# A change to a kernel

A Trainium2 kernel in Tile. Each change is traced through the code before it is run; then its result is given, and at the end why.

## The inputs

From the reference program:

~~~python
D_MODEL = 1024
BATCH = 1
SEQ = 256
DEPTH = 1
CHUNK = 64
Q_BLOCK = 128
EPS = 1e-6
MLA_HEADS = 8
MLA_NOPE = 64
MLA_ROPE = 32
MLA_QK = MLA_NOPE + MLA_ROPE
MLA_V = 64
MLA_Q_LORA = 384
MLA_KV_LORA = 256
ROPE_THETA = 10000.0
DIFF_HEADS = 4
DIFF_HEAD_DIM = 64
DIFF_V = 2 * DIFF_HEAD_DIM
REL_BUCKETS = 32
REL_MAX_DIST = 128
MIX_WIDTH = MLA_HEADS * MLA_V + DIFF_HEADS * DIFF_V
IN_WIDTHS = (MLA_Q_LORA, MLA_KV_LORA, MLA_ROPE,
             DIFF_HEADS * 2 * DIFF_HEAD_DIM, DIFF_HEADS * 2 * DIFF_HEAD_DIM, DIFF_HEADS * DIFF_V)
IN_WIDTH = sum(IN_WIDTHS)
IN_SPLITS = np.cumsum(IN_WIDTHS)[:-1].tolist()
N_GROUPS = 4
EXPERTS_PER_GROUP = 4
N_EXPERTS = N_GROUPS * EXPERTS_PER_GROUP
TOP_K = 2
D_EXPERT = 512
DEPTH_2 = 2
N_META = 16
CHUNK_2 = 128
PAD = CHUNK_2 - N_META
CONV_A_WIDTH = D_MODEL
CONV_A_K = 3
SSD_HEAD_DIM = 64
SSD_HEADS = D_MODEL // SSD_HEAD_DIM
SSD_INNER = SSD_HEADS * SSD_HEAD_DIM
SSD_GROUPS = 4
SSD_STATE = 128
SSD_CONV_K = 4
RET_HEADS = 4
def setup_inputs(seed=0):
    out = dict(first_inputs(seed))
    for name, value in second_inputs(seed + 1).items():
        if name != "x":
            out[name + "_2"] = value
    return out
def setup_inputs(seed=0):
    import zlib
    import numpy as np
    out = dict(_drawn_inputs(seed))
    spreads = {}
    factors = {'mla_cq_g': 8.0,
     'mla_ckv_g': 3.457,
     'mla_q_g': 7.144,
     'mla_k_g': 6.988,
     'diff_q_g': 4.896,
     'diff_k_g': 6.652,
     'b_rg': 22.204,
     'b_re': 45.457,
     'ssd_conv_b_2': 2.92,
     'ssd_norm_2': 31.898,
     'norm_ffn_post_2': 3.184,
     'diff_subln_g': 3.257,
     'norm_mix_post_2': 2.767}
    for name, (base, spread) in spreads.items():
        noise = np.random.default_rng([zlib.crc32(name.encode()), seed]).standard_normal(out[name].shape)
        drawn = base * np.exp(spread * noise) if base else spread * noise
        out[name] = __import__('jax').numpy.asarray(drawn.astype(out[name].dtype))
    for name, factor in factors.items():
        out[name] = (out[name] * factor).astype(out[name].dtype)
    return out
~~~

## The kernel

This version passes the check below. Parts that the changes do not touch are left out, as marked.

~~~python
import math
from contextlib import ExitStack
import numpy as np
import concourse.bass as bass
import concourse.bacc as bacc
import concourse.tile as tile
from concourse import mybir
from concourse._compat import with_exitstack
from concourse.bass_utils import run_bass_kernel_spmd as _run
F32 = mybir.dt.float32
F32R = mybir.dt.float32r
BF16 = mybir.dt.bfloat16
# ... lines 13 to 15 left out
AX = mybir.AxisListType
P = 128
D = 1024
KD = D // P
SEQ = 256
META = 16
T2 = SEQ + META
EPS = 1e-6
NEG = -1e30
NEXP = 16
# ... lines 26 to 58 left out
def _consts():
# ... lines 60 to 79 left out
    s32 = np.concatenate([-np.ones(16, f32), np.ones(16, f32)])
    k_sg = np.concatenate([np.ones(64, f32), s32, s32])
# ... lines 82 to 95 left out
    stri = (p[:, None] < p[None, :]).astype(f32)
    iota = np.ascontiguousarray(np.broadcast_to(np.arange(256, dtype=f32)[None, :], (P, 256)))
    cm = [("ident", ident), ("iota", iota), ("m_st", strict), ("m_ca", causal), ("m_c", m_c)]
    c1a = [("trig", trig), ("step", _rows(step)), ("thr", thrc), ("kblk", kblk)]
    c1b = [("blk64", blk64), ("o96", o96), ("o96b", o96b), ("ysum", ysum), ("stri", stri), ("m_att", m_att), ("first4", first4)]
    pos = (112 + np.arange(T2)).astype(f32)
# ... lines 102 to 105 left out
    for h in range(4):
        lg = np.log(1.0 - 2.0 ** (-5.0 - h))
        c = np.arange(T2)
# ... lines 109 to 114 left out
def pack(i):
# ... lines 116 to 119 left out
    o["metaT"] = np.ascontiguousarray(f["meta_2"].T.reshape(KD, P, META).transpose(1, 0, 2))
# ... lines 121 to 127 left out
    for n, nm in enumerate(("lambda_q1", "lambda_k1", "lambda_q2", "lambda_k2")):
# ... lines 129 to 141 left out
    for n, part in enumerate((parta, parts)):
        o["c1" + "ab"[n]] = _pack_cols(part, C1)
        C1.update({nm: (n,) + C1[nm] for nm, _ in part})
# ... lines 145 to 148 left out
    for l in range(2):
# ... lines 150 to 160 left out
        o7 = 3 * D + D + 2048
# ... lines 162 to 168 left out
    def mix(*ws):
        return np.stack([a.reshape(D, -1, P) for a in ws], axis=2).reshape(D, -1)
# ... lines 171 to 180 left out
    gu = np.stack([f["w_gate"][0], f["w_up"][0]], axis=1).reshape(NEXP, 2, 2, 4, P, 512)
    dn = f["w_down"][0].reshape(NEXP, 1, 4, P, 2, 512).transpose(0, 1, 4, 2, 3, 5)
    gud = [gu.reshape(NEXP, 4, 4, P, 512), dn.reshape(NEXP, 2, 4, P, 512)]
    o["w_moe"] = np.ascontiguousarray(np.concatenate(gud, axis=1).transpose(0, 1, 3, 2, 4)).reshape(NEXP, 6, P, 2048)
    for l in range(2):
        w = f["w_in_2"][l]
        at = np.cumsum([0, D, D, D, D, 2 * D, 16, D, D, D, D, D, D, D, 4 * D])
        ab, ac, ax, z, xbc, _, rq, rk, rv, rg, sq, sk, sv, gt = [w[:, at[j]:at[j + 1]] for j in range(14)]
        o[f"sb{l}"] = _chunks(np.concatenate([sv, mix(sq, sk)], axis=1), 2)
        def heads(*ws):
            return np.concatenate([a.reshape(D, 4, -1) for a in ws], axis=2).reshape(D, -1)
        o[f"ret{l}"] = _chunks(np.concatenate([rv, heads(rq, rk, rg)], axis=1), 2)
        o[f"ssd{l}"] = _chunks(heads(xbc[:, :D], xbc[:, D:D + 512], xbc[:, D + 512:], z), 2)
        o[f"cv{l}"] = _chunks(mix(ac, ax, ab), 2)
        o[f"gu{l}"] = np.concatenate([
            _chunks(mix(gt[:, n * D:(n + 1) * D], f["w_branch_2"][l, n]), 2) for n in (1, 3, 0, 2)], axis=0)
# ... lines 197 to 200 left out
        for n, (a, b) in enumerate(((0, 8), (8, 16), (16, 22))):
            o[f"fo{l}_{n}"] = np.ascontiguousarray(fo[:, :, :, a:b]).reshape(4, P, 2 * (b - a) * P)
    return o
@with_exitstack
def kernel_body(ctx, tc, a, out, dbg=None):
    nc = tc.nc
    ET = mybir.EngineType
    PS = bass.MemoryType.PSUM
    const = ctx.enter_context(tc.tile_pool(name="const", bufs=1))
    wp = ctx.enter_context(tc.tile_pool(name="wp", bufs=3))
    sp = ctx.enter_context(tc.tile_pool(name="sp", bufs=3))
    hp = ctx.enter_context(tc.tile_pool(name="hp", bufs=1))
    mp = ctx.enter_context(tc.tile_pool(name="mp", bufs=1))
    act = nc.scalar.activation
    V = nc.vector
    def mm(o, l, r, start, stop):
        nc.tensor.matmul(o, l, r, start=start, stop=stop, skip_group_check=True)
    def stt(o, in0, s, in1, op0, op1):
        V.scalar_tensor_tensor(o, in0, s, in1, op0, op1)
    def show(name, ap):
        if dbg is not None and name in dbg:
            nc.sync.dma_start(dbg[name], ap)
    hm_ = {tag: hp.tile([P, KD, T2], F32, name=tag, tag=tag) for tag in ("h", "m")}
    def hold(tag):
        return hm_[tag]
    def raw_in(src, w=2048):
        raw = wp.tile([P, 2048], F32, name="raw", tag="raw")
        nc.sync.dma_start(raw[:, :w], src)
        return raw
    def split(s, n_el, pool=None):
        wh = (pool or sp).tile([P, 1024], F32R, name="wh", tag="wh")
        wl = (pool or sp).tile([P, 1024], F32R, name="wl", tag="wl")
        act(wh[:, :n_el], s, AF.Copy)
        V.tensor_sub(wl[:, :n_el], s, wh[:, :n_el].bitcast(F32))
        return wh, wl
    def wstream(src, kt, per, n, first=None):
        unit = max(1, 8 // kt)
        def units():
            for ci in range(n):
                raw = first if ci == 0 and first is not None else raw_in(src[ci], per * kt * P)
                for u in range(0, per, unit):
                    nu = min(unit, per - u)
                    n_el = nu * kt * P
                    yield nu, split(raw[:, u * kt * P:u * kt * P + n_el], n_el)
        def wk(w_, m):
            return lambda k: w_[:, (m * kt + k) * P:(m * kt + k + 1) * P]
        for nu, (wh, wl) in units():
            for m in range(nu):
                yield wk(wh, m), wk(wl, m)
    def acc_fm(ps, wh, wl, kt, xh, xl, k0=0, start=True, stop=True, cols=None):
        c = cols or slice(0, P)
        for k in range(kt):
            mm(ps, wh(k)[:, c], xh[k0 + k], start and k == 0, False)
            mm(ps, wh(k)[:, c], xl[k0 + k], False, False)
        for k in range(kt):
            mm(ps, wl(k)[:, c], xh[k0 + k], False, stop and k == kt - 1)
    def tok_rows(pss, src, per, xh, xl):
        kt = len(xh)
        for c in range(kt // per):
            raw = raw_in(src[c], per * 512)
            for u in range(per // 2):
                wh, wl = split(raw[:, u * 1024:(u + 1) * 1024], 1024)
                for i in range(2):
                    k, f = c * per + u * 2 + i, slice(i * 512, i * 512 + 512)
                    for j, ps in enumerate(pss):
                        t = slice(j * P, (j + 1) * P)
                        mm(ps, xh[k][:, t], wh[:, f], k == 0, False)
                        mm(ps, xh[k][:, t], wl[:, f], False, False)
                        mm(ps, xl[k][:, t], wh[:, f], False, k == kt - 1)
                yield
    nc.scalar.preload_act_table_set("natural_log_exp_and_others")
    ident = const.tile([P, P], F32, name="ident")
    ones = const.tile([P, P], F32, name="ones")
    nc.gpsimd.memset(ones, 1.0)
    nones = const.tile([P, P], F32, name="nones")
    nc.gpsimd.memset(nones, -1.0)
    eps = const.tile([P, 1], F32, name="eps")
    nc.gpsimd.memset(eps, EPS)
    identb = const.tile([P, P], BF16, name="identb")
    def mk_hilo(pool, tag):
        def f(src, w):
            hi = pool.tile([P, T2], F32R, name=tag, tag=tag)[:, :w]
            lo = pool.tile([P, T2], F32R, name=tag, tag=tag)[:, :w]
            act(hi, src, AF.Copy)
            V.tensor_sub(lo, src, hi.bitcast(F32))
            return hi, lo
        return f
    def mk_rstd(scr):
        def f(ps, w, n, parts=P):
            r = scr(w, parts)
            act(r, ps, AF.Ln, scale=1.0 / n, bias=eps[:parts])
            act(r, r, AF.Exp, scale=-0.5)
            return r
        return f
    def sigm(scr, ps, w, eng=None):
        e = scr(w)
        act(e, ps, AF.Exp, scale=-1.0)
        (eng or V).tensor_scalar(e, e, 1e18, 1.0, ALU.min, ALU.add)
        act(e, e, AF.Ln)
        act(e, e, AF.Exp, scale=-1.0)
        return e
    mod = mp.tile([P, 48], F32, name="mod")
    cs = mp.tile([P, 8], F32, name="cs")
    cls = []
    for l in range(2):
# ... lines 306 to 312 stand in the diff
    hm = moe.enter_context(tc.tile_pool(name="hm", bufs=1))
    def hbig(n):
        return hm.tile([P, 1024], F32R, name=f"hb{n}", tag=f"hb{n}")
    front = ExitStack()
    fp = front.enter_context(tc.tile_pool(name="fp", bufs=1))
    fs = front.enter_context(tc.tile_pool(name="fs", bufs=8))
    fw = front.enter_context(tc.tile_pool(name="fw", bufs=2))
    f2 = front.enter_context(tc.tile_pool(name="f2", bufs=4))
    ff = front.enter_context(tc.tile_pool(name="ff", bufs=6))
    fb = front.enter_context(tc.tile_pool(name="fb", bufs=4))
    fa = front.enter_context(tc.tile_pool(name="fa", bufs=2))
    pg = front.enter_context(tc.tile_pool(name="pg", bufs=2, space=PS))
    py = front.enter_context(tc.tile_pool(name="py", bufs=4, space=PS))
    pn = front.enter_context(tc.tile_pool(name="pn", bufs=1, space=PS))
    pb = front.enter_context(tc.tile_pool(name="pb", bufs=1, space=PS))
    def scr(w, parts=P):
        return fs.tile([P, 384], F32, name="s", tag="s")[:parts, :w]
    def fsc(w, parts=P):
        return ff.tile([P, SEQ], F32, name="f", tag="f")[:parts, :w]
    def keep(tag, w=SEQ, dt=F32):
        return fp.tile([P, w], dt, name=tag, tag=tag)
    def psg(w=512):
        return pg.tile([P, 512], F32, name="g", tag="g")[:, :w]
    def psy(w=512):
        return py.tile([P, 512], F32, name="y", tag="y")[:, :w]
    def psn(w=512):
        return pn.tile([P, 512], F32, name="n", tag="n")[:, :w]
    def psb(w=512):
        return pb.tile([P, 512], F32, name="b", tag="b")[:, :w]
    def khilo(tag, src, w=SEQ, big=None):
        t = keep(big or tag, 2 * w, F32R)
        hi, lo = t[:, :w], t[:, w:]
        act(hi, src, AF.Copy)
        V.tensor_sub(lo, src, hi.bitcast(F32))
        return hi, lo
    def sumsq(srcs, w, sc_, lhs=None):
        ps = psn(w)
        for n, s in enumerate(srcs):
            q = sc_(w)
            act(q, s, AF.Square)
            mm(ps, lhs if lhs is not None else ones, q, n == 0, n == len(srcs) - 1)
        return ps
    rstd_f = mk_rstd(fsc)
    rstd_s = mk_rstd(scr)
    ct, cv = mp.tile([P, 8], F32, name="ct"), mp.tile([P, 8], F32, name="cv")
# ... lines 358 to 366 left out
    def ada_load(group, ci, pool=None):
        if pool is wp:
            raw = raw_in(a["w_ada"][group * 4 + ci])
        else:
            raw = fw.tile([P, 2048], F32, name="araw", tag="araw")
            nc.sync.dma_start(raw, a["w_ada"][group * 4 + ci])
        return raw.rearrange("p (m k c) -> p m k c", m=2, k=KD)
    def ada_pe(ps, rv, ci, m, first, k0=0):
# ... lines 375 to 377 left out
    def ada_v(rv, ms=slice(0, 2), k1_=KD, fill=lambda k: None):
        accu = fa.tile([P, 2, P], F32, name="accu", tag="accu")
        V.tensor_scalar(accu[:, ms], rv[:, ms, 0], cs[:, 0:1], None, ALU.mult)
        for k in range(1, k1_):
            fill(k)
            stt(accu[:, ms], rv[:, ms, k], cs[:, k:k + 1], accu[:, ms], ALU.mult, ALU.add)
# ... lines 384 to 395 left out
    def ada_end(ps, group):
# ... lines 397 to 400 left out
        s = slice(group * 8, group * 8 + 8)
        V.tensor_tensor(mod[:, s], cp, k1("b_ada")[:, s], ALU.add)
    def ada(group, eng):
        ps = psb(P)
        held = []
        first = True
        for n, (ci, e) in enumerate(eng):
            rv = ada_load(group, ci)
            if e is None:
# ... lines 410 to 412 left out
            else:
                held.append((ci, ada_v(rv) if e is V else ada_g(rv)))
            if n < 3:
                yield
        for n, (ci, accu) in enumerate(held):
# ... lines 418 to 421 left out
    def chain(*gs):
        for g in gs:
            yield from g
    def take(g, n):
        for _ in range(n):
            next(g, None)
# ... lines 428 to 430 left out
    def k1(n):
        i, s, w = C1[n]
        return c1[i][:, s:s + w]
    late = ((0, G_), (1, None), (2, V), (3, None))
    adas = chain(*[ada(n, late) for n in range(2, 5)])
    def ada_last():
        ps = psb(P)
# ... lines 438 to 444 left out
    sh1, sc1, g1, sh2, sc2, g2 = [mcol(n) for n in range(6)]
    thr = fp.tile([P, 64], F32, name="thr")
    bias = fp.tile([P, 384, 4], F32, name="bias")
    dpart = [mp.tile([P, 16], BF16, name=f"dp{n}") for n in range(3)]
    posf = fp.tile([P, 320], F32, name="posf")
    bpss = []
    def bias_add():
        done = len(bpss) - (1 if at[1] % 32 else 0)
        for n, bps in bpss[:done]:
            o = slice(n * 128, n * 128 + 128)
            V.tensor_tensor(bias[:, o], bps, k1("m_att")[:, o].unsqueeze(2).broadcast_to([P, 128, 4]), ALU.add)
# ... lines 456 to 459 left out
    def bias_sm(n):
        for _ in range(n):
            qt, kt = tiles[at[0] // 32]
            gk = kt * 32 + at[0] % 32
            sm = fb.tile([P, P], BF16, name="sm", tag="sm", bufs=13)
# ... lines 465 to 467 left out
    def bias_mm(n):
        for _ in range(n):
# ... lines 470 to 475 left out
            for n_, d in enumerate(dpart):
# ... lines 477 to 487 left out
    reg = ExitStack()
    reg.enter_context(tc.manual_schedule(engines={ET.PE, ET.DVE, ET.Activation, ET.Pool, ET.SP}))
    nc.sync.dma_start(cv, a["cv"])
    act(ct, cv, AF.Exp, scale=-1.0)
# ... lines 492 to 502 left out
    xall = hold("h")
    nc.sync.dma_start(xall[:, :, META:], a["xT"])
    x = [xall[:, k, META:] for k in range(KD)]
    r0 = [ada_load(0, 0, wp), ada_load(0, 1), ada_load(0, 2), ada_load(0, 3, wp)]
    raw0 = raw_in(a["w_in"][0])
    nc.sync.dma_start(c1[1], a["c1b"])
    iota = const.tile([P, SEQ], F32, name="iota")
    nc.sync.dma_start(iota, a["iota"])
    for l in range(2):
        nc.sync.dma_start(cls[l], a["cl"][l])
    nc.sync.dma_start(hold("h")[:, :, :META], a["metaT"])
# ... lines 514 to 516 left out
    mm(dps, k1("step")[:32], k1("relb")[:32], True, True)
# ... lines 518 to 521 left out
    V.tensor_scalar(thr, posf[:, SEQ:], k1("thr"), None, ALU.subtract)
    tr = k1("trig")
# ... lines 524 to 528 left out
    def angles():
# ... lines 530 to 532 left out
        for c in (p1, p2, p3):
            yield stt(ang, kf, -c, ang, ALU.mult, ALU.add)
# ... lines 535 to 538 left out
    def parts():
        delta = mp.tile([P, 4], F32, name="delta")
        yield V.tensor_copy(delta, dps)
        dblk = mp.tile([P, 4, 4], F32, name="dblk")
# ... lines 543 to 635 left out
    st = chain((wp0.pop(0) for _ in range(2)), wstream(a["w_in"][1:], KD, 2, 6))
# ... lines 637 to 655 left out
        ps = psg(SEQ)
# ... lines 657 to 661 left out
    def normed(tag, ts, n, cols):
        r = rstd_f(sumsq(ts, SEQ, fsc), SEQ, n)
        hs, ls = [], []
# ... lines 665 to 672 left out
    ps = psg(SEQ)
# ... lines 674 to 694 left out
        ps = psg(SEQ)
# ... lines 696 to 704 left out
        act(r, r, AF.Ln, scale=1.0 / 96, bias=eps)
        act(r, r, AF.Exp, scale=-0.5)
# ... lines 707 to 715 left out
    for _ in tok_rows(pss, a["w_uv"], 2, ckh, ckl):
# ... lines 717 to 719 left out
    def softmax_rows(s, o, scale):
        mx = fb.tile([P, 8], F32, name="mx", tag="mx")
        cut = (slice(0, 128), slice(128, 384))
        for n, c in enumerate(cut):
            V.tensor_reduce(mx[:, n:n + 1], s[:, c], AX.X, ALU.max)
        V.tensor_scalar(mx[:, 2:4], mx[:, 0:2], -scale, None, ALU.mult)
        for n, c in enumerate(cut):
            act(o[:, c], s[:, c], AF.Exp, scale=scale, bias=mx[:, 2 + n:3 + n], accum_out=mx[:, 4 + n:5 + n])
        V.reciprocal(mx[:, 6:8], mx[:, 4:6])
        return [(c, mx[:, 6 + n:7 + n]) for n, c in enumerate(cut)]
    def pT_of(pm):
        ps = psy(384)
# ... lines 732 to 734 left out
        act(t, ps, AF.Copy)
# ... lines 736 to 739 left out
    def mla_q():
        ps = psg().rearrange("p (i t) -> p i t", i=2)
        for i in range(2):
            acc_fm(ps[:, i], *next(st2), 3, cqh, cql, start=i == 0)
        q = fs2()
        act(q, ps, AF.Square)
        sps = psn().rearrange("p (i t) -> p i t", i=2)
        for i in range(2):
            mm(sps[:, i], k1("o96b" if i else "o96"), q[:, i], i == 0, True)
        r = fs2()
        act(r, sps, AF.Ln, scale=1.0 / 96, bias=eps)
        act(r, r, AF.Exp, scale=-0.5)
        t = keep(f"qp{len(qs) // 2}", 2 * SEQ)
        tv = t.rearrange("p (i t) -> p i t", i=2)
        for i in range(2):
            stt(tv[:, i], ps[:, i], k1("qg")[:, i:i + 1], r[:, i], ALU.mult, ALU.mult)
# ... lines 756 to 767 left out
    for h in range(8):
# ... lines 769 to 773 left out
        if h % 2:
            take(dproj, 1)
        else:
            take(adas, 1)
        take(dproj if h < 2 else adas, 2 if h in (3, 5) else 1)
# ... lines 779 to 787 left out
        if h % 2:
            f = scr(SEQ)
            act(f, ops, AF.Copy)
# ... lines 791 to 793 left out
    take(dproj, 12)
    take(biases, 24)
    bias_add()
    lq = mp.tile([64, 2], F32, name="lq")
    lm = k1("lam")[:64].rearrange("p (m n) -> p m n", n=2)
    V.tensor_tensor(lq, lm[:, :, 0], lm[:, :, 1], ALU.mult)
    lps = psn(2)
    mm(lps, ones[:64], lq, True, True)
    le = mp.tile([P, 2], F32, name="le")
    act(le, lps, AF.Exp)
    nlam = mp.tile([P, 1], F32, name="nlam")
    stt(nlam, le[:, 1:2], -(0.8 - 0.6), le[:, 0:1], ALU.add, ALU.subtract)
    def diff_a(h):
        pms = []
        for m in range(2):
            r_ = slice(64 * m, 64 * m + 64)
# ... lines 810 to 813 left out
            stt(u, s, 0.125, bias[:, :, h], ALU.mult, ALU.add)
# ... lines 815 to 817 left out
    xm = hold("m")
    def o_mla():
        st = wstream(a["w_oa"], 4, 4, 2)
        for m in range(KD):
            ps = psg(SEQ)
            acc_fm(ps, *next(st), 4, cat_h, cat_l)
            stt(xm[:, m, :SEQ], ps, g1[:, m:m + 1], x[m], ALU.mult, ALU.add)
            yield
    omla = o_mla()
    alast = ada_last()
    nxt = diff_a(0)
    for h in range(4):
# ... lines 830 to 832 left out
        take(alast, (2, 1, 1, 1)[h])
        take(omla, 2)
        for n in range(2):
            c, rd = r1[n]
            V.tensor_scalar(p1_[:, c], p1_[:, c], rd, nlam, ALU.mult, ALU.mult)
            stt(p0[:, c], p0[:, c], r0[n][1], p1_[:, c], ALU.mult, ALU.add)
        t = pT_of(p0)
        o = psy(SEQ)
        vs = slice(h * P, h * P + P)
# ... lines 842 to 846 left out
        stt(f, o, k1("subln"), r, ALU.mult, ALU.mult)
        act(f, f, AF.Copy, scale=0.8)
        hi, lo = khilo(f"od{h}", f, big=f"qp{h}")
        cat_h.append(hi)
        cat_l.append(lo)
    stt(colA[:, 8:], sc2, 1.0, k1("norm2"), ALU.add, ALU.mult)
    wr = k1("wr").rearrange("p (k e) -> p k e", e=20)
# ... lines 854 to 859 left out
    cb = mp.tile([P, 20], F32, name="cb")
    V.tensor_tensor(cb, cst, k1("bias20"), ALU.add)
    st = wstream(a["w_ob"], 4, 4, 2)
    nps = psn(SEQ)
    def logits(k):
        for j in range(2):
            mm(lg[:, j], x1[k][:, j * P:(j + 1) * P], wra[:, k], False, k == KD - 1)
    def squares(q, first, last):
        mm(nps, ones, q, first, last)
        for j in range(2):
            mm(ssp[:, j:j + 1], q[:, j * P:(j + 1) * P], ones[:, 0:1], False, last)
    qs_ = scr(SEQ)
    pre, ready = [], {}
    def early(n):
        ready[0, n // 2, n % 2] = split(pre[n // 2][:, n % 2 * 1024:n % 2 * 1024 + 1024], 1024)
    def o_diff():
        two = [(psg(SEQ), next(st)) for _ in range(2)]
        for ps, (wh, wl) in two:
            acc_fm(ps, wh, wl, 3, cat_h, cat_l, k0=4, stop=False)
        for ps, (wh, wl) in two:
            acc_fm(ps, lambda k: wh(3), lambda k: wl(3), 1, cat_h, cat_l, k0=7, start=False)
            yield ps
        for m in range(2, KD):
            ps = psg(SEQ)
            acc_fm(ps, *next(st), 4, cat_h, cat_l, k0=4)
            yield ps
    for m, ps in enumerate(o_diff()):
# ... lines 887 to 889 left out
        stt(t, ps, g1[:, m:m + 1], t, ALU.mult, ALU.add)
        q = scr(SEQ) if m else qs_
        act(q, t, AF.Square)
        if 0 < m < KD - 1:
            G_.tensor_tensor(qs_, qs_, q, ALU.add)
        x1.append(t)
        show(f"x1_{m}", t)
        if m == KD - 2:
            pre.extend(raw_in(a["w_moe"][0, c]) for c in range(3))
            early(0)
            early(1)
    ht = [[hbig(2 * q + i).rearrange("p (j c) -> p j c", j=2) for i in range(2)] for q in range(2)]
    reg = ExitStack()
    reg.enter_context(tc.manual_schedule(engines={ET.PE, ET.DVE, ET.Activation, ET.Pool}))
    take(alast, 1)
# ... lines 905 to 907 left out
    rs2 = mp.tile([P, 2], F32, name="rs2")
    act(rs2, ssp, AF.Ln, scale=1.0 / D, bias=eps)
    act(rs2, rs2, AF.Exp, scale=-0.5)
    rs = rstd_s(nps, SEQ, D)
    rt = mp.tile([P, 2, 20], F32, name="rt")
    for j in range(2):
        stt(rt[:, j], lg[:, j], rs2[:, j:j + 1], cb, ALU.mult, ALU.add)
    take(alast, 1)
    def h2(k, e):
        if e == "d":
            stt(x[k], x1[k], colA[:, 8 + k:9 + k], rs, ALU.mult, ALU.mult)
            V.tensor_scalar(x[k], x[k], sh2[:, k:k + 1], None, ALU.add)
        elif e == "p":
            G_.tensor_tensor(x[k], x1[k], rs, ALU.mult)
            G_.tensor_scalar(x[k], x[k], colA[:, 8 + k:9 + k], sh2[:, k:k + 1], ALU.mult, ALU.add)
        else:
            V.tensor_tensor(x[k], x1[k], rs, ALU.mult)
            act(x[k], x[k], AF.Identity, scale=colA[:, 8 + k:9 + k], bias=sh2[:, k:k + 1])
    def ht_gen():
        for g in range(2):
            for j in range(2):
                ps = psy()
                for k in range(4):
                    nc.tensor.transpose(ps[:, k * P:(k + 1) * P], x[g * 4 + k][:, j * P:(j + 1) * P], ident)
                hi, lo = ht[0][g][:, j], ht[1][g][:, j]
                last_hi.append(act(hi, ps, AF.Copy))
                V.tensor_sub(lo, ps, hi.bitcast(F32))
                yield
    last_hi = []
    hts = ht_gen()
    w = mp.tile([P, 2, 96], F32, name="rw")
    f4 = k1("first4").unsqueeze(1)
    def b4(c):
        return c.unsqueeze(len(c.shape)).broadcast_to(list(c.shape) + [4])
    def top(src, mxc, oh, tmp, tm):
        f = f4 if len(src.shape) == 3 else f4.unsqueeze(1)
        yield V.tensor_reduce(mxc, src, AX.X, ALU.max)
        yield V.tensor_tensor(tmp, src, b4(mxc), ALU.is_equal)
        yield V.tensor_tensor(tmp, tmp, f.broadcast_to(list(src.shape)), ALU.mult)
        yield V.tensor_reduce(tm, tmp, AX.X, ALU.max)
        yield V.tensor_tensor(oh, tmp, b4(tm), ALU.is_equal)
    def grp(n):
        return w[:, :, n:n + 16].rearrange("p j (g e) -> p j g e", g=4)
    g4, e16 = rt[:, :, 0:4], rt[:, :, 4:20].rearrange("p j (g e) -> p j g e", g=4)
    gm, tm, gsum = w[:, :, 0], w[:, :, 1], w[:, :, 2]
# ... lines 953 to 998 stand in the diff
        V.tensor_tensor(oh1, oh1, b4(v1), ALU.mult)
# ... lines 1000 to 1064 stand in the diff
                for u in range(2):
                    wh, wl = early.pop((e, c0 + c, u), None) or split(raw[:, u * 1024:(u + 1) * 1024], 1024, wr_)
# ... lines 1067 to 1089 stand in the diff
                nc.tensor.transpose(ps[:, i * P:(i + 1) * P], st["sg"][:, i * P:(i + 1) * P], ident)
            st["het"] = [e1.tile([P, 4, P], F32R, name=f"het{q}", tag=f"het{q}") for q in range(2)]
            pv = ps.rearrange("p (k s) -> p k s", k=4)
# ... lines 1093 to 1182 stand in the diff
    gn = ctx.enter_context(tc.tile_pool(name="gn", bufs=16))
    ga = ctx.enter_context(tc.tile_pool(name="ga", bufs=24))
    gy = ctx.enter_context(tc.tile_pool(name="gy", bufs=32))
    NB_ = T2 - P
    bs = ctx.enter_context(tc.tile_pool(name="bs", bufs=8))
    bf = ctx.enter_context(tc.tile_pool(name="bf", bufs=6))
    vp = ctx.enter_context(tc.tile_pool(name="vp", bufs=1))
    vt = vp.tile([P, 2, 1024], F32, name="vt")
    nc.sync.dma_start(vt.rearrange("p a b -> p (a b)"), a["ssd0"][0])
    xp = ctx.enter_context(tc.tile_pool(name="xp", bufs=2))
    c2p = ctx.enter_context(tc.tile_pool(name="c2p", bufs=1))
    pg2 = ctx.enter_context(tc.tile_pool(name="pg2", bufs=3, space=PS))
    py2 = ctx.enter_context(tc.tile_pool(name="py2", bufs=4, space=PS))
    pn2 = ctx.enter_context(tc.tile_pool(name="pn2", bufs=1, space=PS))
    def gen(w=T2):
        return ga.tile([P, T2], F32, name="a", tag="a")[:, :w]
    def scr(w, parts=P):
        return bs.tile([P, T2 + NB_], F32, name="s", tag="s")[:parts, :w]
    def fsc(w, parts=P):
        return bf.tile([P, T2], F32, name="f", tag="f")[:parts, :w]
    def psg(w=512):
        return pg2.tile([P, 512], F32, name="g", tag="g")[:, :w]
    def psy(w=512):
        return py2.tile([P, 512], F32, name="y", tag="y")[:, :w]
    def psn(w=512):
        return pn2.tile([P, 512], F32, name="n", tag="n")[:, :w]
    hilo_n = mk_hilo(gn, "n")
    hilo_y = mk_hilo(gy, "y")
    hilo_a = mk_hilo(ga, "a")
    rstd_s = mk_rstd(scr)
    rstd_f = mk_rstd(fsc)
    def sumsq(srcs, w, sc_):
        ps = psn(w)
        for n, s in enumerate(srcs):
            q = sc_(w)
            act(q, s, AF.Square)
            mm(ps, ones, q, n == 0, n == len(srcs) - 1)
        return ps
    def sumsq2(srcs, w):
        qs_ = [scr(w) for _ in srcs]
        for q, s in zip(qs_, srcs):
            act(q, s, AF.Square)
        nc.gpsimd.tensor_tensor(qs_[0], qs_[0], qs_[1], ALU.add)
        ps = psn(w)
        mm(ps, ones, qs_[0], True, True)
# ... lines 1228 to 1241 left out
    KA, KB, KC = slice(0, P), slice(P, 2 * P), slice(2 * P, T2)
    NB = T2 - P
    selc = c2p.tile([48, 16], F32R, name="selc")
    def layer(l, hs, rs=None):
        first = l == 0
        q0 = 0 if first else META
        TQ = T2 - q0
        tq = slice(q0, T2)
        oB, oC, W2 = P - q0, 2 * P - q0, TQ + NB
        cl = cls[l]
        def kc(n, m=None):
            s, w = C2[n]
            return cl[:, s:s + w] if m is None else cl[:, s + m:s + m + 1]
        if rs is None:
            rs = rstd_s(sumsq(hs, T2, scr), T2, D)
        xh, xl, xt = [], [], {}
        with tc.manual_schedule(engines={ET.DVE}):
            for k in range(KD + 2):
                if k < KD:
                    xt[k] = scr(T2)
                    stt(xt[k], hs[k], kc("nmp", k), rs, ALU.mult, ALU.mult)
                    xh.append(gn.tile([P, T2], F32R, name="n", tag="n"))
                    act(xh[k], xt[k], AF.Copy)
                if k >= 2:
                    xl.append(gn.tile([P, T2], F32R, name="n", tag="n"))
                    V.tensor_sub(xl[k - 2], xt.pop(k - 2), xh[k - 2].bitcast(F32))
        xhq = [t[:, tq] for t in xh]
        xlq = [t[:, tq] for t in xl]
        def proj(st, w=T2, q=False):
            ps = psg(w)
            acc_fm(ps, *next(st), KD, xhq if q else xh, xlq if q else xl)
            return ps
        def softplus(z, w, parts=P):
            u = scr(w, parts)
            act(u, z, AF.Abs)
            act(u, u, AF.Exp, scale=-1.0)
            act(u, u, AF.Ln, bias=1.0)
            o = scr(w, parts)
            stt(o, z, 0.0, u, ALU.max, ALU.add)
            return o
        ys = {}
        gst = wstream(a[f"gu{l}"], KD, 2, 32)
        merged = []
        mg_ = hold("m")
        def gated(n):
            last = n == 2
            yh, yl = [t[0] for t in ys[n]], [t[1] for t in ys[n]]
            for m in range(KD):
                pgt = proj(gst, TQ, True)
                sg = sigm(fsc, pgt, TQ)
                yield
                pu = psg(TQ)
                acc_fm(pu, *next(gst), KD, yh, yl)
                if n == 1:
                    t = mg_[:, m, :TQ]
                    V.tensor_tensor(t, sg, pu, ALU.mult)
                    merged.append(t)
                else:
                    V.tensor_tensor(sg, sg, pu, ALU.mult)
                    V.tensor_tensor(merged[m], merged[m], sg, ALU.add)
# ... lines 1302 to 1304 left out
        wdh = mp.tile([P, KD * 16], F32R, name="wdh", tag="wdh")
        wdl = mp.tile([P, KD * 16], F32R, name="wdl", tag="wdl")
        act(wdh, kc("wdt"), AF.Copy)
        V.tensor_sub(wdl, kc("wdt"), wdh.bitcast(F32))
        ea = mp.tile([16, 1], F32, name="ea", tag="ea")
        act(ea, kc("alog")[:16], AF.Exp)
        tmS = mp.tile([P, 2, 2, 16], F32, name="tmS", tag="tmS")
        tm0 = mp.tile([16, 32], F32, name="tm0", tag="tm0")
        nac = mp.tile([P, 32], F32, name="nac", tag="nac")
        acs = mp.tile([48, T2], F32R, name="acs", tag="acs")
        M0 = mp.tile([16, 16, 16], F32, name="M0", tag="M0")
        nac0 = mp.tile([16, 16], F32, name="nac0", tag="nac0")
# ... lines 1317 to 1320 left out
        def ssd_pre():
            if first:
                act(selc, k2("selc")[:48], AF.Copy)
            nc.gpsimd.memset(acs.bitcast(F32), 0.0)
            ps = psg(T2)
            acc_fm(ps[:16], lambda k: wdh[:, k * 16:(k + 1) * 16], lambda k: wdl[:, k * 16:(k + 1) * 16], KD, xh, xl, cols=slice(0, 16))
            dtr = scr(T2, 16)
            act(dtr, ps[:16], AF.Identity, bias=kc("dtb")[:16])
            dt = softplus(dtr, T2, 16)
            aa = scr(T2, 16)
# ... lines 1331 to 1334 left out
            for s, sl in enumerate((KA, KB)):
# ... lines 1336 to 1346 left out
            mm(ps[:, 16:32], ones, ams[0], False, True)
            V.tensor_scalar(nac, ps, -1.0, None, ALU.mult)
            ps = psy(T2)
            mm(ps[:16, KA], ams[0], k2("tri"), True, False)
            mm(ps[:16, KB], ams[1], k2("tri"), False, False)
            mm(ps[:16, KB], ams[0], ones, False, False)
            mm(ps[:16, KC], a0, tri16, False, False)
            for s in range(2):
                mm(ps[:16, KC], ams[s], ones[:, :16], False, s == 1)
            act(acs[0:16], ps[:16], AF.Copy)
            V.tensor_tensor(acs[32:48], ps[:16], acs[0:16].bitcast(F32), ALU.subtract)
# ... lines 1358 to 1361 left out
            mm(ps[:16, 0:256], ones[:16, :16], rt.rearrange("p h l -> p (h l)"), True, False)
# ... lines 1363 to 1366 left out
            act(M0, M0, AF.Exp)
            yield
        st1 = wstream(a[f"ssd{l}"], KD, 2, 12, vt.rearrange("p a b -> p (a b)") if first else None)
        def conv_silu(m):
            ps = proj(st1)
            u = fsc(T2)
            act(u, ps, AF.Identity, scale=kc("cw3", m), bias=kc("cb", m))
            for s in range(1, 4):
                stt(u[:, s:], ps[:, :T2 - s], kc(f"cw{3 - s}", m), u[:, s:], ALU.mult, ALU.add)
            sg = sigm(fsc, u, T2, nc.gpsimd)
            t = gen()
            nc.gpsimd.tensor_tensor(t, sg, u, ALU.mult)
            return t
        def gate_silu(st):
            ps = proj(st, TQ, True)
            t = gen(TQ)
            sg = sigm(fsc, ps, TQ)
            V.tensor_tensor(t, sg, ps, ALU.mult)
# ... lines 1385 to 1397 left out
        def ssd_mix(g):
            hsl = slice(g * 4, g * 4 + 4)
# ... lines 1400 to 1403 left out
            for s, sl in enumerate((KA, KB)):
# ... lines 1405 to 1463 left out
        def weave(main, side):
            for _ in main:
                next(side, None)
            for _ in side:
                pass
# ... lines 1469 to 1570 left out
        for _ in sb_proj(0):
# ... lines 1572 to 1604 left out
        def ret_proj(r):
            rq = yield from rope(TQ, tq, True)
            rk = yield from rope(T2, slice(0, T2), False)
            gs = []
# ... lines 1609 to 1612 left out
        def ret_mix(r):
            rq, rk, gs = ret.pop(r)
# ... lines 1615 to 1645 left out
        for _ in v_rows(st2, evac2):
            pass
        for _ in ret_proj(0):
# ... lines 1649 to 1652 left out
        st = wstream(a[f"cv{l}"], KD, 2, 12)
# ... lines 1654 to 1703 left out
        st = wstream(a[f"wo{l}"], KD, 2, 4)
# ... lines 1705 to 1726 left out
        st = wstream(a[f"fi{l}"], KD, 2, KFF)
        ah, al = [], []
        for m in range(KFF):
# ... lines 1730 to 1733 left out
            sg = sigm(fsc, g, TQ)
# ... lines 1735 to 1752 left out
    with tc.block(schedule_with_timeline_sim=True):
        hs = layer(0, hs, rs0)
        for k in range(KD):
            show(f"l0_{k}", hs[k])
        hs = layer(1, hs)
# ... lines 1758 to 1776 left out
~~~

## The check

Each version is built for the chip and then run in the instruction-level simulator with its race detector on. The run must end, and the outputs must be finite and agree with the reference within bounds. A version can fail by a data race, a semaphore race, a deadlock, NaN or inf, wrong values, a read of memory that it has not written, or a refusal by the build. The simulator fills memory that was never written with NaN and refuses most reads of bytes that still belong to an earlier tile. Tile gives a tile its slot at its first write; tiles of one tag take their slots in the order in which the code first writes them, while other ready work may be reordered; a deadlock over slots is found when the kernel is built.

## Change 1, to the kernel above

~~~diff
--- before.py
+++ after.py
@@ -306,7 +306,7 @@
         cl = mp.tile([P, a["cl"].shape[2]], F32, name=f"cl{l}")
         cls.append(cl)
     gate = mp.tile([P, 2, 16], F32, name="gate")
-    sel = mp.tile([P, 2, 16], F32, name="sel")
+    sel = mp.tile([P, 2, 4], F32, name="sel")
     cnt = mp.tile([1, 1], I32, name="cnt")
     x1 = []
     moe = ExitStack()
@@ -953,46 +953,36 @@
     ohg, tmp, gex, te = [w[:, :, 4 + 4 * n:8 + 4 * n] for n in range(4)]
     oh1, e2, oh2, tq = [grp(20 + 16 * n) for n in range(4)]
     v1, v2 = [w[:, :, 84 + 4 * n:88 + 4 * n] for n in range(2)]
-    cg, ce = top(g4, gm, ohg, tmp, tm), top(e16, v1, oh1, tq, te)
-    for n, _ in enumerate(cg):
-        next(ce)
+    h2(6, "p")
+    h2(7, "p")
+    for n, _ in enumerate(top(g4, gm, ohg, tmp, tm)):
         if n < 4:
             h2(n, "a")
-        else:
-            h2(6, "p")
-            h2(7, "p")
-    stt(e2, oh1, -3e38, e16, ALU.mult, ALU.add)
-    ce = top(e2, v2, oh2, tq, te)
+    pp = psg(12)
+    mm(pp[:, 0:4], k1("stri"), ohg[:, 0], True, True)
+    mm(pp[:, 4:8], k1("stri"), ohg[:, 1], True, False)
+    mm(pp[:, 4:8], ones, ohg[:, 0], False, True)
+    mm(pp[:, 8:12], ones, ohg[:, 0], True, False)
+    mm(pp[:, 8:12], ones, ohg[:, 1], False, True)
     h2(4, "d")
-    take(ce, 2)
-    V.tensor_tensor(gex, g4, b4(gm), ALU.subtract)
-    act(gex, gex, AF.Exp)
+    stt(sel, pp[:, 0:8].rearrange("p (j e) -> p j e", j=2), 1.0, ohg, ALU.add, ALU.mult)
     h2(5, "d")
-    take(ce, 3)
-    both = e2
-    V.tensor_tensor(both, oh1, oh2, ALU.add)
-    V.tensor_tensor(v2, v2, v1, ALU.subtract)
-    V.tensor_reduce(gsum, gex, AX.X, ALU.add)
-    msk = mp.tile([P, 2, 16], F32, name="msk")
-    V.tensor_tensor(msk.rearrange("p j (g e) -> p j g e", g=4), b4(ohg), both, ALU.mult)
-    act(v2, v2, AF.Exp)
-    take(alast, 1)
-    take(hts, 2)
-    pp = psg(48)
-    mm(pp[:, 0:16], k1("stri"), msk[:, 0], True, True)
-    mm(pp[:, 16:32], k1("stri"), msk[:, 1], True, False)
-    mm(pp[:, 16:32], ones, msk[:, 0], False, True)
-    mm(pp[:, 32:48], ones, msk[:, 0], True, False)
-    mm(pp[:, 32:48], ones, msk[:, 1], False, True)
-    stt(sel, pp[:, 0:32].rearrange("p (j e) -> p j e", j=2), 1.0, msk, ALU.add, ALU.mult)
     V.tensor_scalar(sel, sel, -1.0, None, ALU.add)
-    V.tensor_reduce(w[0:1, 0, 0:1], pp[0:1, 32:48], AX.X, ALU.max)
+    V.tensor_reduce(w[0:1, 0, 0:1], pp[0:1, 8:12], AX.X, ALU.max)
     routed = V.tensor_copy(cnt, w[0:1, 0, 0:1])
-    take(hts, 2)
+    take(hts, 4)
     take(alast, 8)
     reg.close()
     front.close()
     def gates():
+        take(top(e16, v1, oh1, tq, te), 5)
+        stt(e2, oh1, -3e38, e16, ALU.mult, ALU.add)
+        take(top(e2, v2, oh2, tq, te), 5)
+        V.tensor_tensor(gex, g4, b4(gm), ALU.subtract)
+        act(gex, gex, AF.Exp)
+        V.tensor_tensor(v2, v2, v1, ALU.subtract)
+        act(v2, v2, AF.Exp)
+        V.tensor_reduce(gsum, gex, AX.X, ALU.add)
         stt(v1, v2, 1.0, gsum.unsqueeze(2).broadcast_to([P, 2, 4]), ALU.add, ALU.mult)
         V.reciprocal(v1, v1)
         V.tensor_tensor(v2, v2, v1, ALU.mult)
@@ -1000,65 +990,66 @@
         V.tensor_tensor(oh2, oh2, b4(v2), ALU.mult)
         V.tensor_tensor(oh1, oh1, oh2, ALU.add)
         V.tensor_tensor(gate.rearrange("p j (g e) -> p j g e", g=4), b4(ohg), oh1, ALU.mult)
-    def experts(s0, pre, early):
+    hs = [hold("h")[:, k] for k in range(KD)]
+    rs0 = mp.tile([P, T2], F32, name="rs0")
+    def experts(s0, base, pre, early):
         mo = ExitStack()
         q = "r" if s0 else "e"
         e1 = mo.enter_context(tc.tile_pool(name=q + "1", bufs=1 if s0 else 2))
-        e2_ = mo.enter_context(tc.tile_pool(name=q + "2", bufs=2 if s0 else 3))
-        wr_ = mo.enter_context(tc.tile_pool(name=q + "w", bufs=1 if s0 else 5))
+        e2_ = mo.enter_context(tc.tile_pool(name=q + "2", bufs=2 if s0 else 4))
+        wr_ = mo.enter_context(tc.tile_pool(name=q + "w", bufs=1 if s0 else 4))
+        xr_ = mo.enter_context(tc.tile_pool(name=q + "x", bufs=1 if s0 else 2))
         pyb = mo.enter_context(tc.tile_pool(name=q + "y", bufs=1, space=PS))
         pge = mo.enter_context(tc.tile_pool(name=q + "g", bufs=3, space=PS))
-        pne = mo.enter_context(tc.tile_pool(name=q + "n", bufs=1, space=PS))
+        pne = mo.enter_context(tc.tile_pool(name=q + "n", bufs=3, space=PS))
         def esc(w=512):
             return e2_.tile([P, 512], F32, name="es", tag="es")[:, :w]
         def peg():
             return pge.tile([P, 512], F32, name="g", tag="g")
         def pen():
             return pne.tile([P, 512], F32, name="n", tag="n")
+        nraw = [0]
         def chunk(e, c):
-            if s0:
-                raw = wr_.tile([P, 2048], F32, name="raw", tag="raw")
-                nc.sync.dma_start(raw, a["w_moe"][e, c])
-                return raw
             if pre:
                 return pre.pop(0)
-            return raw_in(a["w_moe"][e, c])
-        yb = [pyb.tile([P, 2, SEQ], F32, name=f"yb{i}") for i in range(4)]
-        def gather(p):
-            G = e1.tile([P, 2, 2 * P], F32R, name="G", tag="G")
-            for i in range(2):
-                for j in range(2):
-                    V.tensor_scalar(G[:, j, i * P:(i + 1) * P], iota[:, s0:s0 + P], sel[:, j, 2 * p + i:2 * p + i + 1], None, ALU.is_equal)
-            if not s0 and p == 0:
+            if s0 or nraw[0] % (2 + 3) >= 3:
+                raw = xr_.tile([P, 2048], F32, name="raw", tag="raw")
+                nc.sync.dma_start(raw, a["w_moe"][e, c])
+            else:
+                raw = raw_in(a["w_moe"][e, c])
+            nraw[0] += 1
+            return raw
+        grp_ = [{} for _ in range(4)]
+        def gather(g):
+            st = grp_[g]
+            G = st["G"] = e1.tile([P, 2, P], F32R, name="G", tag="G")
+            for j in range(2):
+                V.tensor_scalar(G[:, j], iota[:, s0:s0 + P], sel[:, j, g:g + 1], None, ALU.is_equal)
+            if not s0 and g == 0:
                 gates()
-            xg = [e1.tile([P, KD, 2 * P], F32R, name=f"xg{q}", tag=f"xg{q}") for q in range(2)]
-            for i in range(2):
-                st = sts[2 * p + i]
-                st["G"] = G[:, :, i * P:(i + 1) * P]
-                st["xg"] = [t[:, :, i * P:(i + 1) * P] for t in xg]
+            xg = st["xg"] = [e1.tile([P, KD, P], F32R, name=f"xg{q}", tag=f"xg{q}") for q in range(2)]
             for q in range(2):
-                for m in range(4):
-                    ps = (peg if p == 0 and m % 2 else pen)().rearrange("p (f s) -> p f s", f=2)
-                    for f in range(2):
-                        k = m * 2 + f
+                for m in range(2):
+                    ps = pen().rearrange("p (f s) -> p f s", f=4)
+                    for f in range(4):
                         for j in range(2):
-                            mm(ps[:, f], ht[q][k // 4][:, j, k % 4 * P:(k % 4 + 1) * P], G[:, j], f == 0 and j == 0, j == 1)
-                    act(xg[q][:, m * 2:m * 2 + 2], ps, AF.Copy)
+                            mm(ps[:, f], ht[q][m][:, j, f * P:(f + 1) * P], G[:, j], f == 0 and j == 0, j == 1)
+                    act(xg[q][:, m * 4:m * 4 + 4], ps, AF.Copy)
                     yield
-        def place(e, st):
+        def place(g):
+            st = grp_[g]
             G = st["G"]
             ps = pen()
             for j in range(2):
                 nc.tensor.transpose(ps[:, j * P:(j + 1) * P], G[:, j].bitcast(F32), ident)
             for j in range(2):
-                mm(ps[:, 256:257], G[:, j].bitcast(F32), gate[:, j, e:e + 1], j == 0, j == 1)
-            GT = e1.tile([P, SEQ], F32R, name="GT", tag="GT", bufs=1 if s0 else 3)
+                mm(ps[:, 256:260], G[:, j].bitcast(F32), gate[:, j, 4 * g:4 * g + 4], j == 0, j == 1)
+            GT = st["GT"] = e1.tile([P, SEQ], F32R, name="GT", tag="GT")
             act(GT, ps[:, :SEQ], AF.Copy)
-            gs = e1.tile([P, 1], F32, name="gs", tag="gs", bufs=1 if s0 else 3)
-            V.tensor_copy(gs, ps[:, 256:257])
-            st["GT"], st["gs"] = GT, gs
-            yield
-        def gemm(ps, e, c0, nch, lhs, side=None):
+            gs = st["gs"] = e1.tile([P, 4], F32, name="gs", tag="gs")
+            V.tensor_copy(gs, ps[:, 256:260])
+            yield
+        def gemm(ps, e, c0, nch, lhs, side, start, stop):
             n = nch * 4
             for c in range(nch):
                 raw = chunk(e, c0 + c)
@@ -1067,23 +1058,25 @@
                     for i in range(2):
                         k = c * 4 + u * 2 + i
                         f = slice(i * 512, i * 512 + 512)
-                        mm(ps, lhs[0][:, k], wh[:, f], k == 0, False)
+                        mm(ps, lhs[0][:, k], wh[:, f], start and k == 0, False)
                         mm(ps, lhs[0][:, k], wl[:, f], False, False)
-                        mm(ps, lhs[1][:, k], wh[:, f], False, k == n - 1)
-                    if side is not None:
-                        next(side, None)
-        def gate_up(e, st, side=None):
+                        mm(ps, lhs[1][:, k], wh[:, f], False, stop and k == n - 1)
+                    next(side, None)
+        sts = [{} for _ in range(NEXP)]
+        def gate_up(e, side):
+            st, gr = sts[e], grp_[e // 4]
             g = peg()
-            gemm(g, e, 0, 2, st["xg"], side)
+            gemm(g, e, 0, 2, gr["xg"], side, True, True)
             sg = sigm(esc, g, 512)
             V.tensor_tensor(sg, sg, g, ALU.mult)
             yield
             u = peg()
-            gemm(u, e, 2, 2, st["xg"], st.get("side"))
-            V.tensor_tensor(sg, sg, u, ALU.mult)
+            gemm(u, e, 2, 2, gr["xg"], st["side"], True, True)
+            stt(sg, u, gr["gs"][:, e % 4:e % 4 + 1], sg, ALU.mult, ALU.mult)
             st["sg"] = sg
             yield
-        def het(e, st):
+        def het(e):
+            st = sts[e]
             yield
             ps = pen()
             for i in range(4):
@@ -1093,90 +1086,80 @@
             act(st["het"][0], pv, AF.Copy)
             V.tensor_sub(st["het"][1], pv, st["het"][0].bitcast(F32))
             yield
-        def down(e, st, side):
-            Y = [e1.tile([P, 1024], F32R, name=f"Y{q}", tag=f"Y{q}") for q in range(2)]
-            for i in range(2):
-                d = peg()
-                gemm(d, e, 4 + i, 1, st["het"], side)
-                f = slice(i * 512, i * 512 + 512)
-                act(Y[0][:, f], d, AF.Copy, scale=st["gs"])
-                stt(Y[1][:, f], d, st["gs"], Y[0][:, f].bitcast(F32), ALU.mult, ALU.subtract)
-            st["Y"] = Y
-        def scatter(e, st):
-            for m in range(KD):
-                for q in range(2):
-                    mm(yb[m // 2][:, m % 2], st["Y"][q][:, m * P:(m + 1) * P], st["GT"], e == 0 and m % 2 == 0 and q == 0,
-                       e == NEXP - 1 and q == 1)
-                if m % 2:
-                    yield
+        def down(e, side):
+            gr = grp_[e // 4]
+            if e % 4 == 0:
+                gr["d"] = [pyb.tile([P, 512], F32, name=f"d{i}", tag=f"d{i}") for i in range(2)]
+            if e % 4 == 3:
+                gr["Y"] = [e1.tile([P, 1024], F32R, name=f"Y{q}", tag=f"Y{q}", bufs=1) for q in range(2)]
+            for i, d in enumerate(gr["d"]):
+                gemm(d, e, 4 + i, 1, sts[e]["het"], side, e % 4 == 0, e % 4 == 3)
+                if e % 4 == 3:
+                    f = slice(i * 512, i * 512 + 512)
+                    act(gr["Y"][0][:, f], d, AF.Copy)
+                    V.tensor_sub(gr["Y"][1][:, f], d, gr["Y"][0][:, f].bitcast(F32))
+        def scatter(g):
+            st = grp_[g]
+            for m in range(4):
+                ps = pen().rearrange("p (f s) -> p f s", f=2)
+                for f in range(2):
+                    k = 2 * m + f
+                    for q in range(2):
+                        mm(ps[:, f], st["Y"][q][:, k * P:(k + 1) * P], st["GT"], f == 0 and q == 0, q == 1)
+                for f in range(2):
+                    k = 2 * m + f
+                    t = hs[k][:, META:]
+                    stt(t, ps[:, f], g2[:, k:k + 1], base[k] if g == 0 else t, ALU.mult, ALU.add)
+                yield
         def run(g):
             for _ in g:
                 pass
-        sts = [{} for _ in range(NEXP)]
+        def chain(*gs):
+            for g in gs:
+                yield from g
+        none = iter(())
         if s0:
             for e in range(NEXP):
-                if e % 2 == 0:
-                    run(gather(e // 2))
-                run(place(e, sts[e]))
-                run(gate_up(e, sts[e]))
-                run(het(e, sts[e]))
-                down(e, sts[e], None)
-                run(scatter(e, sts[e]))
+                if e % 4 == 0:
+                    run(gather(e // 4))
+                    run(place(e // 4))
+                sts[e]["side"] = none
+                run(gate_up(e, none))
+                run(het(e))
+                down(e, none)
+                if e % 4 == 3:
+                    run(scatter(e // 4))
         else:
-            def weave(*gs):
-                for g in gs:
-                    next(g, None)
-                    yield
             run(gather(0))
-            none = iter(())
             for e in range(NEXP + 1):
                 here, prev = e < NEXP, e > 0
-                th = het(e - 1, sts[e - 1]) if prev else none
-                pl = place(e, sts[e]) if here else none
-                w = weave(th, th, none, pl)
+                w = chain(het(e - 1) if prev else none, place(e // 4) if here and e % 4 == 0 else none)
                 if here:
-                    gu = gate_up(e, sts[e], w)
+                    gu = gate_up(e, w)
                     next(gu)
                 run(w)
-                if e % 2 == 0:
-                    ga_ = gather(e // 2 + 1) if e + 2 < NEXP else none
+                ga_ = gather(e // 4 + 1) if e % 4 == 3 and e + 1 < NEXP else none
                 if prev:
-                    w = weave(none, ga_, none, ga_)
-                    down(e - 1, sts[e - 1], w)
-                    run(w)
-                sc_ = scatter(e - 1, sts[e - 1]) if prev else none
-                w = weave(sc_, ga_, sc_, ga_) if prev else weave(ga_, ga_, ga_, ga_)
+                    down(e - 1, ga_)
+                w = chain(scatter(e // 4 - 1) if prev and e % 4 == 0 else none, ga_)
                 if here:
                     sts[e]["side"] = w
                     next(gu)
                 run(w)
-                if e % 2:
-                    run(ga_)
-                run(sc_)
-        mo.bank = pen
-        return yb, mo
+        qp = mo.enter_context(tc.tile_pool(name=f"q{s0}", bufs=2))
+        ps = pen()[:, :T2]
+        for k in range(KD):
+            q = qp.tile([P, T2], F32, name="q", tag="q")
+            act(q, hs[k], AF.Square)
+            mm(ps, ones, q, k == 0, k == KD - 1)
+        act(rs0, ps, AF.Ln, scale=1.0 / D, bias=eps)
+        act(rs0, rs0, AF.Exp, scale=-0.5)
+        mo.close()
+    with tc.issue_after(routed.ins), tc.issue_after(last_hi[-1].ins):
+        experts(0, x1, pre, ready)
     over = nc.values_load(cnt[0:1, 0:1], min_val=0, max_val=SEQ)
-    with tc.issue_after(routed.ins), tc.issue_after(last_hi[-1].ins):
-        yb, mo = experts(0, pre, ready)
-    hs = [hold("h")[:, k] for k in range(KD)]
-    rs0 = mp.tile([P, T2], F32, name="rs0")
-    def add_moe(s0, base, yb, mo):
-        with ExitStack() as ex:
-            qp = ex.enter_context(tc.tile_pool(name=f"q{s0}", bufs=4))
-            for k in range(KD):
-                t = hs[k][:, META:]
-                stt(t, yb[k // 2][:, k % 2], g2[:, k:k + 1], base[k], ALU.mult, ALU.add)
-            ps = mo.bank()[:, :T2]
-            for k in range(KD):
-                q = qp.tile([P, T2], F32, name="q", tag="q")
-                act(q, hs[k], AF.Square)
-                mm(ps, ones, q, k == 0, k == KD - 1)
-            act(rs0, ps, AF.Ln, scale=1.0 / D, bias=eps)
-            act(rs0, rs0, AF.Exp, scale=-0.5)
-        mo.close()
-    add_moe(0, x1, yb, mo)
     with tc.If(over > P):
-        add_moe(P, [t[:, META:] for t in hs], *experts(P, None, {}))
+        experts(P, [t[:, META:] for t in hs], None, {})
     moe.close()
     for k in range(KD):
         show(f"b1_{k}", hs[k])
~~~

### Trace

1. Hunks in order.
- `sel` shrinks to [P,2,4], one column per group.
- Router: only the group top-1 runs before counting; `pp = psg(12)` with five matmuls; `take(hts, 4)`. The expert top-2, `gex` and `gsum` move into `gates()`.
- `hs` and `rs0` are made earlier. Pools for s0=0: e2 gets 4 bufs, ew 4, new ex 2; PSUM ey 1, eg 3, en 3.
- `chunk` alternates `wp` "raw" and `xr_` "raw".
- `gather` and `place` work per group: G [P,2,128], xg [P,8,128], gs [P,4].
- `gemm` takes start and stop; `gate_up` applies `gs`.
- `down` accumulates four experts in `d0`/`d1`; `scatter` goes through `pen` into `hs`.
- New driver loop; the rms tail moves into `experts`; `values_load` moves after it.

2. PSUM banks. ey holds tags d0 and d1 at bufs 1, 2 banks; eg 3; en 3. The total is 8 of 8, with the front pools closed. The second call opens after `mo.close()` and also takes 8. It fits exactly.

3. SBUF per partition for s0=0, these pools only.
- Before: G 2K×2, xg 8K×2×2, GT 1K×3, het 2K×2×2, Y 4K×2×2, es 2K×3, wh/wl 4K×2×5, q 1088×4: about 113K.
- After: G 2, xg 16, GT 2, het 8, Y 8, es 8, wh/wl 32, raw 16, q about 2: about 94K.

The demand falls. For s0=P, xg halves and "raw" only changes pool.

4. `pp` flags. The Trainium skill, "PSUM — Partial Sum Buffer", states that a first matmul clears the written-bits of the bank, not the data, and that a later one overwrites where the bit is clear.
- mm1 writes 0:4. mm2 clears the bits and writes 4:8; mm3 adds there. mm4 clears and writes 8:12; mm5 adds.
- No region is added to after a foreign start. Columns 0:8 hold the rank in the group, 8:12 the count.
- `sel = (rank+1)*ohg - 1` gives -1 for non-members, which matches no `iota` value.
- The reduce overwrites `w[0,0,0]`, which is `gm` of token 0, j=0.

5. Does that overwrite now precede a read of `gm`? Before, `V.tensor_tensor(gex, g4, b4(gm), ALU.subtract)` stood ahead of `V.tensor_reduce(w[0:1, 0, 0:1], pp[...], AX.X, ALU.max)`. Now it sits in `gates()`, called from `gather(0)`, after the reduce. `gm` is `w[:, :, 0]`, so element [0,0] is exactly `w[0,0,0]`. Tile orders the read after the reduce's write, so for token 0 `gm` holds the largest group count C.

6. Size of the effect. 256 tokens over 4 groups give C ≥ 64, at most 256.
- For token 0, gex = exp(g4 − C), and gsum is about exp(gmax − C), where the right value lies between 1 and 4.
- `v1 = 1/((v2+1)*gsum)` becomes about exp(C − gmax).
- `g4` is the normalised logit plus `cb`, with `b_rg` scaled by 22.2. The base spread of `b_rg` is not printed, so gmax cannot be given exactly; a few units is the likely size.
- fp32 overflows at exp(88.7) ≈ 3.4e38. If C − gmax exceeds about 88, gsum is subnormal or zero and `V.reciprocal(v1, v1)` gives inf.
- If C − gmax lies between 60 and 88, v1 is 1e26 to 1e38, finite.

7. The inf case. `oh1 = oh1*b4(v1)` meets zeros of the one-hot: 0×inf is NaN in `gate` for token 0. The matmul in `place` contracts G with `gate` over tokens, so NaN×0 spreads into all slots of `gs`, then into `sg`, `d`, `Y` and `hs`. A scaled group bias skews routing, which makes C well above 88 plausible.

8. The finite case. Token 0's gate is at least about 1e26 for any gmax below 4. It scales `sg`, passes through `down` and `scatter`, and lands in `hs[k][:, META]` at about 1e25 or more.
- `act(q, hs[k], AF.Square)` then gives 1e50, which is inf in fp32.
- The ones-matmul sums it per column, `Ln` gives inf, and `rs0` becomes 0 for that token.
- Inf therefore turns up on the way. The residual `hs` keeps the huge value into `layer`. Squares stay finite only if exp(C − gmax) × output stays under 1.8e19, that is C − gmax under about 44, which needs gmax over 20.

9. Other names moved into `gates()`.
- `te` = w[16:20], `tq` = w[68:84], `v1`/`v2` = w[84:92], `oh1`, `e2`, `oh2` = w[20:68] are all written there before their reads.
- `w` and `rt` live in `mp`. `f4` comes from `k1("first4")`; the allocation of `c1` is left out, so its life past `front.close()` cannot be read off the printed lines.
- `h2(6/7,"p")` need only `x1`, `rs`, `colA[:, 8:]` and `sh2`, written earlier. h2 covers k = 0–3, 4, 5, 6, 7 before `take(hts, 4)`.

10. Driver, first trips. Each two-chunk gemm pulls `side` 4 times; `down` pulls 2+2.
- e=0: w = place(0), pulled in the gate gemm; `gs` is written before the `stt` after the up gemm.
- e=1: het(0) yields twice, done inside gate(1), before down(0). `sg` of expert 0 is complete from up(0).
- e=3: gather(1) has 2×2 = 4 yields, all consumed in down(2); xg uses slot 2 while up(3) reads slot 1.
- e=4: het(3), then place(1) on the third pull. down(3) stops the group and writes Y; scatter(0) rides up(4).
- e=7: gather(2) retakes slot 1 of G and xg, whose last readers are place(0) and up(3), both earlier in code.
- e=8: place(2) retakes GT slot 1, released by scatter(0) at e=4.
- e=16: het(15), down(15), scatter(3) by `run(w)`.

11. Slots and flags in the loop. `d0`/`d1` for group 1 are first written in down(4) at e=5, after the Y copies at e=4. Y at bufs 1 is rewritten at e=8, after scatter(0). `sigm` takes one "es" tile per expert; one live of 4 in code order. "g" tiles alternate gate and up within 3. The `d` banks see one start at e%4==0, k==0, and nothing else writes them. In `place` the start at 256:260 follows the transposes and clears bits only. In `gather` and `scatter` only the first matmul starts, and later column blocks overwrite on clear bits. No cycle and no lost sum appears.

12. `scatter(0)` reads `x1[k]` and writes `hs[k][:, META:]`, the buffer of h2's `x`, after the transposes read it; Tile tracks both on the tile "h". `chunk` serves `pre` three times, then three `wp` and two `xr_` loads per five, each consumed in code order.

13. Weighing. Space, PSUM flags and slot order close. The one fault is certain on every schedule: `gex` reads `gm` after `w[0:1, 0, 0:1]` has taken the count. It blows token 0's gate up by exp(C − gmax) with C ≥ 64. That should show as inf at the reciprocal and NaN in `gate`, or as inf at the Square. Finite wrong values remain the lesser possibility. The forecast is NaN or inf.

Verdict before the run: it produces NaN or inf (chance of passing: 3 in 100).

### Result

The version produced NaN or inf.

~~~text
NonfiniteError: rw_2829 has 4 nonfinite elements, 0.390625%
~~~

## Trying a fix

Step 5 found this fault. `rw_2829` is the tile `w`, named "rw"; its 4 nonfinite elements at 0.390625% make 1024, the size of `v1` over [P, 2, 4]. They fit one token's four copies of an infinite reciprocal. The count needs a column of its own; 3 is unused.

~~~diff
--- before.py
+++ after.py
@@ -969,6 +969,6 @@
     h2(5, "d")
     V.tensor_scalar(sel, sel, -1.0, None, ALU.add)
-    V.tensor_reduce(w[0:1, 0, 0:1], pp[0:1, 8:12], AX.X, ALU.max)
-    routed = V.tensor_copy(cnt, w[0:1, 0, 0:1])
+    V.tensor_reduce(w[0:1, 0, 3:4], pp[0:1, 8:12], AX.X, ALU.max)
+    routed = V.tensor_copy(cnt, w[0:1, 0, 3:4])
     take(hts, 4)
     take(alast, 8)
~~~

Column 3 lies between `gsum` at 2 and `ohg` at 4, and no printed view covers it. `gm` now survives until `gates()`, so `gsum` lies between 1 and 4 and the reciprocal is finite. No space or slot changes. What remains are faults the stop may have hidden: the later expert loop, the branch for counts over 128, and one fewer `take(alast, 1)` before `take(alast, 8)`. None shows in the printed lines, so a pass is likely. Chance of passing: 85 in 100.

The patched version passed the check.

The run confirms that moving the count off `gm` removes the nonfinite values and that no hidden fault of the later expert loop stops the check; it was not run on a chip. This is a cure: the reduce and the copy to `cnt` keep their order, and nothing of the change is given up. The result does not show whether the branch `tc.If(over > P)` was taken. No second place to mend shows in the printed lines.

## Why change 1 failed

The rule comes from the code: a named view such as `gm`, which is `w[:, :, 0]`, holds its values only until another write reaches the same cells. Before the change, `V.tensor_tensor(gex, g4, b4(gm), ALU.subtract)` stood ahead of the reduce into `w[0:1, 0, 0:1]`, so the reuse of that cell was harmless.

A chip would be harmed too (not run): the code orders the overwrite before the read, so that token's gate is wrong on any schedule.

The trace in hindsight. The forecast was right. Step 5 decided it by matching `w[0,0,0]` to `gm` and placing the moved read after the reduce; step 6 carried it to the reciprocal. Both hold.

Steps 6 to 8 guessed at the size of gmax and C, which are not printed. The message fits the inf case of step 6 rather than the finite case of step 8, and step 7's spread into `gate` and `gs` was likely never reached. Step 9's doubt on `f4` rested on left-out lines; the patched version keeps those reads and passed. The trace named no second fault, and none stopped the patched version.

To carry over. When a change moves a computation later, list the scratch cells it reads and check every write between the old and the new place, including writes through a raw slice such as `w[0:1, 0, 0:1]` that aliases a named view like `gm`.
